# A change to a kernel

A Trainium2 kernel in raw Bass. Each change is traced through the code before it is run; then its result is given, and at the end why.

## The inputs

From the reference program:

~~~python
D_MODEL = 1024
BATCH = 1
SEQ = 128
DEPTH = 1
DEC_BATCH = 1
DEC_SEQ = 128
PAST_LEN = 128
GRID_W = 64
POOL_WIDTH = 512
POOL_GROUPS = 4
POOL_GROUP_DIM = POOL_WIDTH // POOL_GROUPS
POOL_WINDOWS = (2, 4, 8, 16)
RWKV_WIDTH = 512
RWKV_HEAD_SIZE = 64
RWKV_HEADS = RWKV_WIDTH // RWKV_HEAD_SIZE
DECAY_LORA = 64
AAA_LORA = 64
GATE_LORA = 128
N_EXPERTS = 32
TOP_K = 4
D_FF = 1024
SWIGLU_ALPHA = 1.702
SWIGLU_LIMIT = 7.0
RMS_EPS = 1e-6
GN_EPS = 1e-5 * RWKV_HEAD_SIZE
N_MOD = 6
OFF_R = POOL_WIDTH
OFF_MERGE = OFF_R + 3 * RWKV_WIDTH + 2 * DECAY_LORA + 2 * AAA_LORA + GATE_LORA
IN_COLS = OFF_MERGE + 2 * D_MODEL
SHIFT_COLS = OFF_MERGE - OFF_R
kernel_name = "pool_birwkv7_moe_prefix_dit"
~~~

The reference program's inputs, by name, type and shape:

~~~text
x_prompt: float32 [1, 128, 1024]
x_sample: float32 [1, 128, 1024]
state_fwd: float32 [1, 1, 8, 64, 64]
state_bwd: float32 [1, 1, 8, 64, 64]
c: float32 [1, 1024]
c_ctx: float32 [1024]
w_mod: float32 [1, 1024, 6144]
b_mod: float32 [1, 6144]
norm_mix_w: float32 [1, 1024]
w_in: float32 [1, 1024, 4480]
b_merge: float32 [1, 2048]
pool_w: float32 [1, 4, 128, 128]
pool_scale: float32 [1, 512]
w_pool_out: float32 [1, 512, 1024]
shift_mu: float32 [1, 1920]
decay_w0: float32 [1, 2, 512]
decay_w2: float32 [1, 2, 64, 512]
iclr_a0: float32 [1, 2, 512]
iclr_a2: float32 [1, 2, 64, 512]
gate_w2: float32 [1, 128, 512]
k_k: float32 [1, 512]
k_a: float32 [1, 512]
r_k: float32 [1, 8, 64]
ln_x_w: float32 [1, 512]
ln_x_b: float32 [1, 512]
w_rwkv_out: float32 [1, 512, 1024]
w_o: float32 [1, 1024, 1024]
norm_ffn_w: float32 [1, 1024]
router_w: float32 [1, 1024, 32]
router_b: float32 [1, 32]
expert_w_gu: float32 [1, 32, 1024, 2048]
expert_b_gu: float32 [1, 32, 2048]
expert_w_down: float32 [1, 32, 1024, 1024]
expert_b_down: float32 [1, 32, 1024]
norm_final_w: float32 [1024]
~~~

## The kernel

This version passes the check below. Parts that the changes do not touch are left out, as marked.

~~~python
import concourse.bass as bass
from concourse import mybir
from contextlib import ExitStack
F32 = mybir.dt.float32
I32 = mybir.dt.int32
U32 = mybir.dt.uint32
ALU = mybir.AluOpType
ACT = mybir.ActivationFunctionType
AX = mybir.AxisListType
P = 128
D = 1024
T = 128
NS = 2
TT = NS * T
KT = D // P
POOLW = 512
RW = 512
NT = RW // P
# ... lines 19 to 24 left out
NE = 32
FF = 1024
SLOTS = 64
EXTRA = 16
# ... lines 29 to 89 left out
CHUNKS, AT = front_chunks()
# ... lines 91 to 99 left out
def trunk_kernel(nc, A, O, scratch):
    ctx = ExitStack()
    sems = {}
    def S(name):
        if name not in sems:
            sems[name] = ctx.enter_context(nc.semaphore(name))
        return sems[name]
# ... lines 107 to 109 left out
    ident = sb("ident", [P, P])
    ones = sb("ones", [P, P])
    upp = sb("upp", [P, P])
# ... lines 113 to 121 left out
    iota2 = sb("iota2", [P, P])
    eidx = sb("eidx", [P, P])
    iota3 = sb("iota3", [P, 3])
# ... lines 125 to 142 left out
    grow = rows_a[0:4 * NS * KT, :]
    x = sb("x", [P, NS, D])
    stat = sb("stat", [P, 8])
    hnT = sb("hnT", [P, KT, TT])
    pr = sb("pr", [P, RTILES, TT])
    raw = sb("raw", [P, 4, TT])
# ... lines 149 to 155 left out
    fin = sb("fin", [P, 2, NT])
    gate = sb("gate", [P, NT, TT])
    corr = sb("corr", [P, NT, TT])
    pmT = sb("pmT", [P, 4, TT])
# ... lines 160 to 177 left out
    mrow_b = pmT[:].rearrange("p c t -> p (c t)").rearrange("p (g n) -> p g n", g=4)
# ... lines 179 to 186 left out
    mt6 = hnT[:].rearrange("p k t -> p (k t)").rearrange("p (s d i t) -> p s d i t", s=NS, d=2, i=2 * NT)
    s0p = hnT[:, 0:4, :].rearrange("p k t -> p (k t)").rearrange("p (i h v) -> p i h v", i=2 * NT, h=2)
# ... lines 189 to 194 left out
    xn = ring[:, 8, :].rearrange("p (s c) -> p s c", s=NS)
    junk = ring[:, 9, :].rearrange("p (s c) -> p s c", s=NS)
    bfin = raw[:].rearrange("p c t -> p (c t)").rearrange("p (d q t) -> p d q t", d=2, q=NT)
    bkt = pr[:, 0:8, :].rearrange("p c t -> p (c t)").rearrange("p (j d c) -> p j d c", j=2, d=2)
# ... lines 199 to 206 stand in the diff
    sqj = [(gate, kk)[i // 4][:, i % 4, :] for i in range(8)]
    ms = kt_[:].rearrange("p d s c t -> p (d s c t)").rearrange("p (m t) -> p m t", m=KT)
    gbc = pr[:, 0:8, :].rearrange("p m t -> p (m t)").rearrange("p (s c) -> p s c", s=NS)
    bgu = area[:, 0:512]
# ... lines 211 to 214 left out
    rtw = sb("rtw", [P, KT, NE])
    rtb = sb("rtb", [NE, 1])
    xg = gate[:].rearrange("p c t -> p (c t)")[:, 0:512].rearrange("p (k h s) -> p k h s", k=4, h=2)
    xgt = raw[:].rearrange("p c t -> p (c t)")[:, 0:512]
    quad = sb("quad", [P, NE])
    gsb = gate[:].rearrange("p c t -> p (c t)")[:, 512:1024]
    sgb = corr[:].rearrange("p c t -> p (c t)")[:, 0:512]
    lcb = corr[:].rearrange("p c t -> p (c t)")[:, 512:1024]
    act_ = pmT[:].rearrange("p c t -> p (c t)")[:, 0:512]
    actT = pmT[:].rearrange("p c t -> p (c t)")[:, 512:1024].rearrange("p (j h s) -> p j h s", j=4, h=2)
    ysb = [kk[:].rearrange("p c t -> p (c t)")[:, 0:512], raw[:].rearrange("p c t -> p (c t)")[:, 512:1024]]
    combT = kk[:, 3, :].rearrange("p (s t) -> p s t", s=NS)
    pwt = kk[:].rearrange("p c t -> p (c t)")[:, 512:768].rearrange("p (i t) -> p i t", i=NS)
    p2 = vt[:, 0, 0:256].rearrange("p (i s) -> p i s", i=NS)
# ... lines 229 to 231 left out
    top8 = sb("top8", [P, NS, 8])
    idx8 = sb("idx8", [P, NS, 8], U32)
    idxf = sb("idxf", [P, NS, 8])
    tw = sb("tw", [P, NS, 4])
    twn = sb("twn", [P, NS, 4])
    sel = sb("sel", [P, NS, NE])
    comb = sb("comb", [P, NS, NE])
    tick = sb("tick", [P, 1])
    rank = sb("rank", [P, NS, NE])
# ... lines 241 to 244 left out
    cnt = sb("cnt", [NE, 8])
    fl = sb("fl", [NE, 3])
    posc = sb("posc", [NE, 3])
    oh16 = sb("oh16", [NE, 3, EXTRA])
    e16 = sb("e16", [NE, 2, EXTRA])
    item = sb("item", [1, ITEMS + 1], I32)
    base = sb("base", [P, ITEMS])
    fstat = sb("fstat", [P, 4])
    more = sb("more", [P, 2, CW])
    msf, x1f, prf, xf = (a[:].rearrange(r) for a, r in ((kt_, "p d s c t -> p (d s c t)"), (hnT, "p k t -> p (k t)"),
# ... lines 255 to 259 left out
    banks = [ctx.enter_context(nc.psum_tensor(f"bank{i}", [P, 512], F32)) for i in range(8)]
    def ring_in(c):
        n = CHUNKS[c][2]
        rt = min(KT, CW // n)
        return ring[:, slot_of(c), 0:rt * n].rearrange("p (k n) -> p k n", k=rt)
# ... lines 265 to 268 left out
        return banks[2 + u % 2][:, 0:TT]
    MODA_BANK = (5, 7)
    CUM_BANK = (4, 5, 6, 7, 4, 5, 4, 5)
    U_BANK = ((4, 5), (6, 7), (4, 5), (6, 7))
# ... lines 273 to 280 stand in the diff
    def _(sp):
        sp.dma_start(x[:, 0, :], A["x_prompt"][0]).then_inc(S("x_in"), 16)
        sp.dma_start(x[:, 1, :], A["x_sample"][0]).then_inc(S("x_in"), 16)
        def rows(dst, at, ap, n, s):
# ... lines 285 to 293 left out
        def chunk(c):
# ... lines 295 to 297 left out
            sp.dma_start(ring_in(c), src).then_inc(S(f"slot{slot_of(c)}_full"), 16)
# ... lines 299 to 310 left out
        def next_chunk(c):
            name_, count = freed(c)
            sp.wait_ge(S(name_), count)
# ... lines 314 to 344 left out
        def once_half(u, i):
            src = unit_src(FIRST if u in ONCE[FIRST] else SECOND, u)
            if u == 3 and i == 0:
                for j in range(2):
                    sp.dma_start(once[u][i][j], src[:, 1024 * j:1024 * (j + 1)]).then_inc(S(f"slot{2 * u + 1}_full"), 16)
            else:
                dst = {2: (area[:, 1024:3072], x1f), 3: (None, xf), 4: (msf, prf[:, 0:CW]), 5: (more[:, 0, :], more[:, 1, :])}[u][i]
                sp.dma_start(dst, src[:, CW * i:CW * (i + 1)]).then_inc(S(f"slot{2 * u + 1}_full"), 16)
        once_half(5, 0)
        once_half(5, 1)
        sp.wait_ge(S("y_mm"), 1)
        for c in (AT["PO", 0], AT["PO", 1], AT["RO", 0]):
            chunk(c)
        sp.wait_ge(S("u_mm"), 4)
        for i in range(2):
            chunk(AT["WO", i])
        expert_unit(0, 2)
        sp.wait_ge(S("y_mm"), 2)
        chunk(AT["RO", 1])
# ... lines 364 to 367 left out
        sp.wait_ge(S("rout_mm"), 8)
        expert_unit(0, 4)
        sp.wait_ge(S("rout_used"), KT)
        expert_unit(0, 1)
# ... lines 372 to 377 stand in the diff
        first_half(0, 1)
        once_half(4, 0)
        sp.wait_ge(S("wo_used"), 8)
# ... lines 381 to 392 stand in the diff
                expert_unit(e, u)
        def after(e, units, of):
            for u in units:
                sp.wait_ge(S("chunk_used"), NU * e + u + 1)
# ... lines 397 to 410 left out
        sp.wait_ge(S("late_dve"), DONE["items"])
        n_items = sp.value_load(item[0:1, ITEMS:ITEMS + 1], min_val=NE, max_val=NE + EXTRA)
# ... lines 413 to 419 left out
    def _(pool):
        g = nc.gpsimd
        n = [0]
        def step(ins):
            n[0] += 1
            ins.then_inc(S("pool_step"), 1)
            pool.wait_ge(S("pool_step"), n[0])
        def signal(ins, name, count):
            ins.then_inc(S(name), 1)
            pool.wait_ge(S(name), count)
# ... lines 430 to 482 left out
        pool.wait_ge(S("front_mm"), AFTER["rk"])
# ... lines 484 to 491 left out
        pool.dma_start(scratch.rearrange("g s (k p) -> (g s k) p", p=P), grow).then_inc(S("gates_out"), 16)
# ... lines 493 to 499 left out
        for s in range(NS):
            pool.dma_start(gbc[:, s, :], scratch[0, s:s + 1, :].to_broadcast([P, D])).then_inc(S("gbc_in"), 16)
        for s in range(NS):
            pool.dma_start(scale2[:, s, :], scratch[2, s:s + 1, :].to_broadcast([P, D])).then_inc(S("mod_in"), 16)
        for s in range(NS):
            pool.dma_start(shift2[s], scratch[3, s:s + 1, :].to_broadcast([P, D])).then_inc(S("mod_in"), 16)
        for h in range(2):
            pool.dma_start(gt2[1][h * SLOTS:(h + 1) * SLOTS, :],
                           scratch[1, 1:2, h * 512:(h + 1) * 512].to_broadcast([SLOTS, 512])).then_inc(S("gt2_in"), 16)
# ... lines 509 to 511 left out
        for h in range(2):
            pool.dma_start(gt2[0][h * SLOTS:(h + 1) * SLOTS, :],
                           scratch[1, 0:1, h * 512:(h + 1) * 512].to_broadcast([SLOTS, 512])).then_inc(S("gt2_in"), 16)
# ... lines 515 to 519 left out
    def _(pe):
        mm = nc.tensor.matmul
        tr = nc.tensor.transpose
        pe.wait_ge(S("consts_ready"), IDENT)
        pe.wait_ge(S("rows_a_in"), 96)
        tr(banks[0][:, 0:96], rows_a[:], ident[0:96, 0:96]).then_inc(S("front_mm"), 1)
# ... lines 526 to 556 left out
        tr(banks[0][:, 128:183], rows_b[:], ident[0:55, 0:55]).then_inc(S("front_mm"), 1)
# ... lines 558 to 580 left out
        mm(banks[5][:, :], ones[:], pband[:].rearrange("p g t -> p (g t)"), start=True, stop=True).then_inc(S("front_mm"), 1)
# ... lines 582 to 631 left out
        def cum(i):
# ... lines 633 to 635 left out
            name, count = (("gate_ready", 1), ("gate_ready", 2), ("s0_ready", 1), ("a_ready", 4),
                           ("cum_used", 1), ("cum_used", 2), ("cum_used", 5), ("cum_used", 6))[i]
            pe.wait_ge(S(name), count)
# ... lines 639 to 656 left out
        def u_mats(s, d):
            n = 2 * s + d
            pe.wait_ge(S("scan_ops_ready"), s + 1)
            name, count = (("cum_used", 8), ("kk_ready", 1), ("umat_ev", 2), ("umat_ev", 4))[n]
            pe.wait_ge(S(name), count)
# ... lines 662 to 922 left out
        def grow_turn():
            pe.wait_ge(S("gcol_ready"), 1)
            pe.wait_ge(S("bk_ready"), 4)
            tr(banks[6][0:64, 0:P], gcol[:].rearrange("p g s k -> p (g s k)"), ident[:]).then_inc(S("late_mm"), 1)
# ... lines 927 to 961 left out
        last.then_inc(S("late_mm"), 1)
# ... lines 963 to 976 left out
        for q in range(NT):
            last = mm(banks[5][32 * q:32 * q + 32, 0:TT], hsum[:], raw[:, q, :], start=True, stop=True)
        last.then_inc(S("late_mm"), 1)
        branch("PO", pmT, "pout_mm", range(2, 4))
# ... lines 981 to 985 left out
        last.then_inc(S("late_mm"), 1)
        branch("PO", pmT, "pout_mm", range(4, KT))
        pe.wait_ge(S("yn_ready"), 1)
        pe.wait_ge(S("router_in"), 32)
        for k in range(KT):
            last = mm(banks[7][0:NE, 0:NS], rtw[:, k, :], modb[:, 1, k, :], start=(k == 0), stop=(k == KT - 1))
        last.then_inc(S("late_mm"), 1)
        branch("RO", kk, "rout_mm", range(KT))
        pe.wait_ge(S("late_dve"), DONE["shift"])
        mm(banks[7][:, NE:NE + NS * NE], ones[0:NE, :], lg[0:NE, :, :].rearrange("p s e -> p (s e)"), start=True, stop=True).then_inc(S("late_mm"), 1)
        def x1_turn(c):
# ... lines 997 to 1010 stand in the diff
            return mm(banks[j][:, :], ident[:], x[:, s, h * 512:(h + 1) * 512], start=True, stop=True)
        pe.wait_ge(S("rout_used"), KT)
        for c in range(4):
            arrived(pe, AT["WO", c])
            for s in range(NS):
                n = 2 * c + s
# ... lines 1017 to 1023 stand in the diff
                    x1_turn(c - 1)
            if c == 1:
# ... lines 1026 to 1051 stand in the diff
                    c = 2 * jj + i
                    last = tr(banks[6][:, c * P:(c + 1) * P], xgt[:, 2 * P * jj + i:2 * P * (jj + 1):2], ident[:])
            last.then_inc(S("xgT_done"), 1)
        G, L, DN = banks[4], banks[5], banks[7]
        def up_bias(b, r):
            for h in range(2):
                q = slice((r + h) * NE, (r + h + 1) * NE)
                last = mm(b[h * SLOTS:(h + 1) * SLOTS, :], sele[q, :], bgu[q, :], start=True, stop=False)
            return last
        pe.wait_ge(S("bgu_in"), 64)
        pe.wait_ge(S("sele_ready"), 1)
# ... lines 1063 to 1075 stand in the diff
            mm(banks[7][:, 128:128 + EXTRA], ones[0:NE, :], e16[:, 1, :], start=True, stop=True)
            pe.wait_ge(S("late_dve"), DONE["comb"])
            for s in range(NS):
                for h in range(2):
                    last = mm(banks[7][h * SLOTS:h * SLOTS + NE, 256 + s * T:256 + (s + 1) * T], comb[:, s, :], ident[:], start=True, stop=True)
            last.then_inc(S("late_mm"), 1)
        def down_bias():
            pe.wait_ge(S("late_dve"), DONE["combT"])
            for s in range(NS):
                for h in range(2):
                    r = slice(h * SLOTS, h * SLOTS + NE)
                    mm(banks[2 * s + h][:, :], combT[r, s, :], bdg[r, s, :], start=False, stop=True, skip_group_check=True)
# ... lines 1088 to 1091 left out
        def up_part(u, b, j, w):
            for i in range(2):
                for h in range(2):
                    last = mm(b[h * SLOTS:(h + 1) * SLOTS, :], xg[:, 2 * (u % 2) + i, u // 2, :], w(u, i, j)[:, h * 512:(h + 1) * 512],
# ... lines 1096 to 1101 left out
        def expert(it, skipped, outside=()):
            pe.wait_ge(S("xg_ready"), it + 1)
            for u in range(GU_UNITS):
                if u in outside:
# ... lines 1106 to 1111 stand in the diff
                    up_part(u, L, 1, w).then_inc(S("chunk_used"), 1)
            last.then_inc(S("g_mm"), 1)
            for u in range(2, GU_UNITS):
                up_part(u, L, 1, from_once if u in outside else from_ring).then_inc(S("chunk_used"), 1)
            pe.wait_ge(S("sel_ready"), it + 2)
            gather()
            pe.wait_ge(S("act_ready"), it + 1)
            for i in range(4):
                last = tr(G[:, i * P:(i + 1) * P], act_[:, i::4], ident[:])
            last.then_inc(S("actT_done"), 1)
            pe.wait_ge(S("pw_ready"), it + 1)
            for s in range(NS):
                last = tr(L[:, s * T:(s + 1) * T], pw[:, s, :], ident[:])
            last.then_inc(S("pwt_done"), 1)
            pe.wait_ge(S("xgt_ready"), it + 2)
            gather_turn()
# ... lines 1128 to 1162 left out
        pe.wait_ge(S("late_dve"), DONE["items"])
# ... lines 1164 to 1167 left out
    def _(act):
        af = nc.scalar.activation
        act.wait_ge(S("x_in"), 32)
        act.wait_ge(S("consts_ready"), IDENT)
        for s in range(NS):
            af(junk[:, s, :], x[:, s, :], ACT.Square, accum_out=stat[:, s:s + 1]).then_inc(S("sq_done"), 1)
        act.wait_ge(S("sq_done"), 2)
        af(stat[:, 2:4], stat[:, 0:2], ACT.Sqrt, bias=epsr[:], scale=1.0 / D).then_inc(S("rms1_ready"), 1)
        act.wait_ge(S("prm_ready"), 1)
        af(csig[:].rearrange("p s k -> p (s k)"), prm[:, 0:16], ACT.Sigmoid).then_inc(S("csig_ready"), 1)
        for g in range(2):
            act.wait_ge(S("moda_mm"), MC * (g + 1))
            af(mrow_a[:, g, :], banks[MODA_BANK[g]][:, 0:TT], ACT.Copy).then_inc(S("mrow_ready"), 1)
        act.wait_ge(S("front_mm"), AFTER["xnT"])
        act.wait_ge(S("moda_ready"), 1)
        for k in range(4):
            for s in range(NS):
                o = (k % 2) * TT + s * T
                last = af(hnT[:, k, s * T:(s + 1) * T], banks[1 + k // 2][:, o:o + T], ACT.Identity,
                          bias=moda[:, 0, k, s:s + 1], scale=moda[:, 1, k, s:s + 1])
            last.then_inc(S("hna_ready"), 1)
        def raw_out(n):
# ... lines 1190 to 1192 left out
            af(raw[:, n % 4, :], banks[n % 2][:, 0:TT], ACT.Copy).then_inc(S("raw_copied"), 1)
        def b_out(r):
            act.wait_ge(S("modb_mm"), MC * (r + 1))
            af(mrow_b[:, r, :], unit_bank(2 * r), ACT.Copy).then_inc(S("fill_used"), 1)
        def b_turn_out(r):
            act.wait_ge(S("modbt_mm"), r + 1)
            af(modt[:, r, :, :].rearrange("p (j h) s -> p h j s", h=2),
               unit_bank(2 * r + 1).rearrange("p (h j s) -> p h j s", h=2, j=MG)[:, :, :, 0:NS], ACT.Copy).then_inc(S("fill_used"), 1)
        def merge_out(m):
# ... lines 1202 to 1204 left out
            af(merge[:, m, :], unit_bank(m), ACT.Sigmoid, bias=prm[:, 80 + m:81 + m]).then_inc(S("fill_used"), 1)
# ... lines 1206 to 1208 left out
        def iclr_out(j):
            d = j // 2
            act.wait_ge(S("a_done"), min(j + 1, 2))
            for q in range(2 * (j % 2), 2 * (j % 2) + 2):
                last = af(aa[:, d, q, :], banks[4 + j][:, (q % 2) * TT:(q % 2 + 1) * TT], ACT.Sigmoid,
                          bias=prb[:, 19 + 4 * d + q:20 + 4 * d + q])
            last.then_inc(S("a_ready"), 1)
        def gate_out(j):
            act.wait_ge(S("front_mm"), AFTER["gate0"] + j)
            af(gate[:, 2 * j:2 * j + 2, :].rearrange("p c t -> p (c t)"), banks[4 + j][:, :], ACT.Copy).then_inc(S("gate_ready"), 1)
        def cum_out(i):
# ... lines 1220 to 1228 left out
            af(bt[:, d, s, 2 * t2:2 * t2 + 2, :], incl, ACT.Exp, scale=DECAY).then_inc(S("cum_used"), 1)
# ... lines 1230 to 1245 left out
        act.wait_ge(S("front_mm"), AFTER["s0"])
        af(s0t[:].rearrange("p i v -> p (i v)"), banks[6][:, :], ACT.Copy).then_inc(S("s0_ready"), 1)
# ... lines 1248 to 1260 left out
        act.wait_ge(S("front_mm"), AFTER["norm"])
# ... lines 1262 to 1273 left out
        for s in range(NS):
            af(utok[:, s, :], banks[s][:, :], ACT.Copy).then_inc(S("utok_ready"), 1)
        for s in range(NS):
            act.wait_ge(S("front_mm"), AFTER["vt0"] + s)
            af(vt[:, s, :], banks[6 + s][:, :], ACT.Copy).then_inc(S("vt_ready"), 1)
# ... lines 1279 to 1282 left out
        act.wait_ge(S("front_mm"), AFTER["pooled"])
        for j in range(2):
            af(pooled[:, 2 * j:2 * j + 2, :].rearrange("p g t -> p (g t)"), banks[6 + j][:, :], ACT.Copy).then_inc(S("pooled_ready"), 1)
        merge_out(2)
        merge_out(3)
        def states_out(j):
            act.wait_ge(S("rkk_ready"), 1)
            for d in range(2):
                act.wait_ge(S("bk_done"), 2 * j + d + 1)
                af(bkt[:, j, d, :], banks[6 + d][:, :], ACT.Copy).then_inc(S("bk_ready"), 1)
        states_out(0)
        act.wait_ge(S("front_mm"), AFTER["mixed"])
# ... lines 1295 to 1303 left out
        def m5_out(n):
            act.wait_ge(S("m5_mm"), n + 1)
            af(mt5[:, n, :, :].rearrange("p q t -> p (q t)"), banks[n % 2][:, 0:TT], ACT.Copy).then_inc(S("m5_ev"), 1)
# ... lines 1307 to 1319 left out
        def m6_out(s, d):
            act.wait_ge(S("m6_mm"), 2 * s + d + 1)
            af(mt6[HI, s, d, :, :].rearrange("p i t -> p (i t)"), banks[d][HI, :], ACT.Copy).then_inc(S("m6_ev"), 1)
        def x6_out(s, d):
# ... lines 1324 to 1329 left out
            af(dst, ps.rearrange("p (i t) -> p i t", i=2 * NT), ACT.Copy, scale=-1.0).then_inc(S("x6_ev"), 1)
        def z_out(s, d):
# ... lines 1332 to 1336 left out
            af(zs[:, d, :, :].rearrange("p i v -> p (i v)"), banks[d][:, :], ACT.Copy, scale=-1.0).then_inc(S("z_ev"), 1)
        def u_out(s, d):
# ... lines 1339 to 1344 left out
            af(us[:, d, :, :, :].rearrange("p q h v -> p (q h v)"), banks[d][:, :], ACT.Copy).then_inc(S("u_ev"), 1)
# ... lines 1346 to 1361 left out
        for h in range(2):
            r = slice(h * HS, (h + 1) * HS)
            for dd in range(2):
                last = af(so[r, dd * NT:(dd + 1) * NT, :], banks[2 + dd][r, :].rearrange("p (q k) -> p q k", q=NT)[:, :, r], ACT.Copy)
# ... lines 1366 to 1371 left out
                act.dma_start(O[2 + dd][0, 0].rearrange("(q h) v k -> h v q k", h=2)[h],
                              so[h * HS:(h + 1) * HS, dd * NT:(dd + 1) * NT, :]).then_inc(S("stored"), 16)
        act.wait_ge(S("late_mm"), AFTER["var"])
        act.wait_ge(S("y_evac"), 2)
# ... lines 1376 to 1382 stand in the diff
            af(sqj[n], x[:, s, 256 * c:256 * (c + 1)], ACT.Square, accum_out=sqp[:, s, c:c + 1]).then_inc(S("sq_done"), 1)
            if c and s == 0:
                x1_out(c - 1)
# ... lines 1386 to 1403 stand in the diff
            gathered_out(it + 2)
            act.wait_ge(S("pwt_done"), it + 1)
            af(pwt.rearrange("p s t -> p (s t)"), banks[5][:, 0:TT], ACT.Copy).then_inc(S("pwt_ready"), 1)
            gather_turn_out(it + 2)
        with act.Fori(0, NE - 1) as it:
            expert(it)
        act.wait_ge(S("late_dve"), DONE["items"])
        n_items = act.value_load(item[0:1, ITEMS:ITEMS + 1], min_val=NE, max_val=NE + EXTRA)
        with act.Fori(NE - 1, n_items) as it:
            expert(it)
        af(fstat[:, 2:4], stat[:, 6:8], ACT.Sqrt, bias=epsr[:], scale=1.0 / D).then_inc(S("sq_done"), 1)
        for s in range(NS):
            act.wait_ge(S(("scattered_ctx", "scattered_lat")[s]), n_items)
            for h in range(2):
                af(hnT[:, 2 * (2 * s + h):2 * (2 * s + h) + 2, :].rearrange("p k t -> p (k t)"), banks[2 * s + h][:, :], ACT.Square,
                   accum_out=stat[:, 2 * s + h:2 * s + h + 1]).then_inc(S("sq_done"), 1)
            act.wait_ge(S("sum_ready"), s + 1)
            af(fstat[:, 2 + s:3 + s], fstat[:, s:s + 1], ACT.Sqrt, bias=epsr[:], scale=1.0 / D).then_inc(S("rms3_ready"), 1)
# ... lines 1422 to 1425 left out
    def _(dve):
        v = nc.vector
        MUL, ADD, SUB = ALU.mult, ALU.add, ALU.subtract
        n = [0]
        def step(ins):
            n[0] += 1
            ins.then_inc(S("dve_step"), 1)
        def sync():
            dve.wait_ge(S("dve_step"), n[0])
        def own(ins):
            step(ins)
            sync()
        def last_of(name, count):
            dve.wait_ge(S(name), count)
# ... lines 1440 to 1443 left out
        dve.wait_ge(S("front_mm"), AFTER["prmT"])
# ... lines 1445 to 1447 left out
        for s in range(NS):
            v.tensor_scalar(xn[:, s, :], x[:, s, :], stat[:, s:s + 1], None, MUL).then_inc(S("xn_ready"), 1)
# ... lines 1450 to 1455 left out
        dve.wait_ge(S("front_mm"), AFTER["prbT"])
# ... lines 1457 to 1463 left out
        v.tensor_scalar(kam[:], prb[:, 31:35], -1.0, 1.0, MUL, ADD).then_inc(S("prb_ready"), 1)
# ... lines 1465 to 1470 left out
        v.scalar_tensor_tensor(moda[:, 1, :, :], moda[:, 1, :, :], 1.0, col(prm[:, 64:72], NS), ADD, MUL).then_inc(S("moda_ready"), 1)
        last_of("moda_ready", 1)
        dve.wait_ge(S("front_mm"), AFTER["xnT"])
# ... lines 1474 to 1483 left out
        v.tensor_scalar(tri[:, 1, 0:T], mqr[:, 1, 1, :], rowlo[:], -1.0, ADD, ADD).then_inc(S("tri_ready"), 1)
        dve.wait_ge(S("front_mm"), AFTER["pcnt"])
# ... lines 1486 to 1489 left out
        v.tensor_tensor(pband[:], pband[:], bc(ident[:], 4), SUB).then_inc(S("pband_ready"), 1)
# ... lines 1491 to 1522 left out
        for i in range(4):
            dve.wait_ge(S("z_done"), i % 2 + 1)
            v.tensor_tensor(sig[:, i // 2, i % 2, :], banks[4 + i][:, :], w0row[:, i // 2, :], ADD).then_inc(S("zb_ready"), 1)
# ... lines 1526 to 1531 left out
        v.tensor_tensor(corr[:], kk[:], kk[:], MUL).then_inc(S("ksq_ready"), 1)
# ... lines 1533 to 1545 left out
        dve.wait_ge(S("front_mm"), AFTER["inorm"])
# ... lines 1547 to 1563 left out
        v.tensor_copy(tick[:], ones[:, 0:1]).then_inc(S("fin_ready"), 1)
# ... lines 1565 to 1567 left out
        for i in range(4):
            dve.wait_ge(S("umat_mm"), i + 1)
            dve.wait_ge(S("cum_done"), 8)
            for h in range(2):
                v.tensor_tensor(Um[:, 8 * i + 4 * h:8 * i + 4 * h + 4, :], banks[U_BANK[i][h]][:].rearrange("p (i t) -> p i t", i=4),
                                bc(upp[:], 4), MUL).then_inc(S("umat_ev"), 1)
# ... lines 1574 to 1585 left out
        dve.wait_ge(S("front_mm"), AFTER["rk"])
# ... lines 1587 to 1648 left out
        def y_out(s):
            dve.wait_ge(S("y_mm"), s + 1)
            v.tensor_tensor(kk[:, :, s * T:(s + 1) * T], banks[0][:].rearrange("p (q t) -> p q t", q=NT),
                            corr[:, :, s * T:(s + 1) * T], ADD).then_inc(S("y_evac"), 1)
        y5_out(0)
        y5_out(1)
        dve.wait_ge(S("late_mm"), AFTER["grow"])
        v.tensor_copy(grow, banks[6][0:64, 0:P]).then_inc(S("grow_ready"), 1)
# ... lines 1657 to 1671 left out
        dve.wait_ge(S("late_mm"), AFTER["mean"])
# ... lines 1673 to 1677 left out
        v.tensor_tensor(raw[:], kk[:], kk[:], MUL).then_inc(S("ysq_ready"), 1)
        dve.wait_ge(S("gstd_ready"), 1)
        v.reciprocal(hst, hst).then_inc(S("istd_ready"), 1)
        def merge_pool(m):
            dve.wait_ge(S("pout_mm"), m + 1)
            v.tensor_tensor(ms[:, m, :], merge[:, m, :], banks[m % 4][:, 0:TT], MUL).then_inc(S("pout_used"), 1)
        for m in range(4):
            merge_pool(m)
        dve.wait_ge(S("late_mm"), AFTER["istd"])
# ... lines 1687 to 1695 left out
        dve.wait_ge(S("late_mm"), AFTER["shift"])
        own(v.tensor_scalar(cnt[:, 4:4 + NS], banks[7][0:NE, 0:NS], rtb[:, 0:1], None, ADD))
        for s in range(NS):
            last = v.tensor_scalar(lg[0:NE, s, :], ident[0:NE, 0:NE], cnt[:, 4 + s:5 + s], None, MUL)
            if s == 0:
                step(last)
        last.then_inc(S("late_dve"), 1)
        for s in range(NS):
            last = v.tensor_tensor(rws[:, s, :, :], rtw[:], modb[:, 2, :, s].unsqueeze(2).to_broadcast([P, KT, NE]), MUL)
            if s == 0:
                step(last)
        last.then_inc(S("late_dve"), 1)
        last_of("yn_ready", 1)
        last_of("pout_used", KT)
        for m in range(KT):
            dve.wait_ge(S("rout_mm"), m + 1)
            own(v.tensor_tensor(gate[:, m % 4, :], merge[:, KT + m, :], banks[m % 4][:, 0:TT], MUL))
            v.tensor_tensor(ms[:, m, :], ms[:, m, :], gate[:, m % 4, :], ADD).then_inc(S("rout_used"), 1)
        dve.wait_ge(S("late_mm"), AFTER["shiftb"])
# ... lines 1715 to 1721 stand in the diff
        dve.wait_ge(S("gbc_in"), 32)
        for c in range(4):
            for s in range(NS):
# ... lines 1725 to 1731 stand in the diff
            if c == 0:
                dve.wait_ge(S("mod_in"), 64)
            if c < 3:
                last_of("wo_used", 2 * c + 2)
                for s in range(NS):
                    step(v.tensor_tensor(x2t[:, s, cs], x[:, s, cs], scale2[:, s, cs], MUL))
        x1_out(3)
        dve.wait_ge(S("sq_done"), 10)
        v.reduce_sum(stat[:, 4:6], sqp, axis=AX.X).then_inc(S("late_dve"), 1)
        last_of("wo_used", 8)
        for s in range(NS):
            step(v.tensor_tensor(x2t[:, s, cs], x[:, s, cs], scale2[:, s, cs], MUL))
        dve.wait_ge(S("rms2_ready"), 1)
        sync()
        v.reciprocal(stat[:, 4:6], stat[:, 6:8]).then_inc(S("late_dve"), 1)
        last_of("late_dve", DONE["r2"])
        def choose(n, e):
            for s in range(NS):
                last = v.tensor_scalar(p2[:, s, :], iota2[:], base[:, bass.ds(n, 1)], rank[:, s, bass.ds(e, 1)], ADD, ALU.is_equal)
            last.then_inc(S("sel_ready"), 1)
        dve.wait_ge(S("late_mm"), AFTER["logits"])
        for s in range(NS):
            step(v.scalar_tensor_tensor(lg[:, s, :], banks[4 + s][:, 0:NE], stat[:, 4 + s:5 + s], cst[:, s, :], MUL, ADD))
        sync()
        for s in range(NS):
            step(v.max(top8[:, s, :], lg[:, s, :]))
        sync()
        for s in range(NS):
            step(v.max_index(idx8[:, s, :], top8[:, s, :], lg[:, s, :]))
        sync()
        own(v.tensor_copy(idxf[:], idx8[:]))
        dve.wait_ge(S("consts_ready"), LISTS)
        def over_choices(ap):
            return ap.unsqueeze(3).to_broadcast([P, NS, 4, NE])
        iot = iota2[:, 0:NE].unsqueeze(1).unsqueeze(1).to_broadcast([P, NS, 4, NE])
# ... lines 1767 to 1791 stand in the diff
        own(v.tensor_tensor(twn[:], tw[:], fstat[:, 2:4].unsqueeze(2).to_broadcast([P, NS, 4]), MUL))
        own(v.tensor_tensor(cw4, oh4, over_choices(twn[:]), MUL))
        v.reduce_sum(comb[:], cw4.rearrange("p s j e -> p s e j"), axis=AX.X).then_inc(S("late_dve"), 1)
        dve.wait_ge(S("gt2_in"), 64)
        last_of("late_dve", DONE["comb"])
        def expert(it, e, nxt):
            dve.wait_ge(S("sel_ready"), it + 1)
            for s in range(NS):
                last = v.tensor_scalar(pw[:, s, :], p2[:, s, :], comb[:, s, bass.ds(e, 1)], None, MUL)
            last.then_inc(S("pw_ready"), 1)
            dve.wait_ge(S("pw_ready"), it + 1)
            dve.wait_ge(S("gathered"), it + 1)
# ... lines 1804 to 1813 left out
            v.scalar_tensor_tensor(act_, lcb, 1.0, sgb, ADD, MUL).then_inc(S("act_ready"), 1)
            dve.wait_ge(S("actT_done"), it + 1)
            v.tensor_copy(actT.rearrange("p j h s -> p (j h s)"), banks[4][:, :]).then_inc(S("actT_ready"), 1)
            dve.wait_ge(S("sele_used"), it + 1)
            expert_row(nxt)
            dve.wait_ge(S("chunk_used"), it * NU + NU)
            v.tensor_tensor(ysb[0], banks[7][:, :], gt2[0], MUL).then_inc(S("ysb_ready"), 1)
# ... lines 1821 to 1828 stand in the diff
        for h in range(2):
            r = slice(h * SLOTS, h * SLOTS + NE)
            step(v.tensor_copy(combT[r, :, :].rearrange("p s t -> p (s t)"), banks[7][r, 256:512]))
        sync()
        v.tensor_copy(tick[:], ones[:, 0:1]).then_inc(S("late_dve"), 1)
        step(v.tensor_copy(item[0:1, NE:NE + EXTRA], banks[7][0:1, 96:96 + EXTRA]))
        step(v.tensor_scalar(base[:, NE:NE + EXTRA], banks[7][:, 128:128 + EXTRA], 1.0, None, ADD))
        own(v.tensor_scalar(item[0:1, ITEMS:ITEMS + 1], banks[7][0:1, 66:67], float(NE), None, ADD))
        v.tensor_copy(tick[:], ones[:, 0:1]).then_inc(S("late_dve"), 1)
        with dve.Fori(MIDDLE, NE - 1) as it:
            expert(it, it, it + 1)
        dve.wait_ge(S("late_dve"), DONE["items"])
        n_items = dve.value_load(item[0:1, ITEMS:ITEMS + 1], min_val=NE, max_val=NE + EXTRA)
# ... lines 1842 to 1846 left out
        for s in range(NS):
            dve.wait_ge(S("sq_done"), 13 + 2 * s)
            v.tensor_tensor(fstat[:, s:s + 1], stat[:, 2 * s:2 * s + 1], stat[:, 2 * s + 1:2 * s + 2], ADD).then_inc(S("sum_ready"), 1)
            dve.wait_ge(S("rms3_ready"), s + 1)
            own(v.reciprocal(fstat[:, 2 + s:3 + s], fstat[:, 2 + s:3 + s]))
            for h in range(2):
                cs = slice(512 * h, 512 * h + 512)
                v.scalar_tensor_tensor(x[:, s, cs], banks[2 * s + h][:, :], fstat[:, 2 + s:3 + s], wfin[h], MUL, MUL).then_inc(S("out_ready"), 1)
# ... lines 1855 to 1876 left out
~~~

## The check

Each version is built for the chip and then run in the instruction-level simulator with its race detector on. The run must end, and the outputs must be finite and agree with the reference within bounds. A version can fail by a data race, a semaphore race, a deadlock, NaN or inf, wrong values, a read of memory that it has not written, or a refusal by the build. The simulator fills memory that was never written with NaN and refuses most reads of bytes that still belong to an earlier tile.

## Change 1, to the kernel above

~~~diff
--- before.py
+++ after.py
@@ -199,8 +199,8 @@
     area = qr[:].rearrange("p d s c k t -> p (d s c k t)")
     merge = ring[:, 2:4, :].rearrange("p g (m t) -> p (g m) t", m=KT)
     x2t = bt[:].rearrange("p d s c t -> p (d s c t)").rearrange("p (s c) -> p s c", s=NS)
-    XT = (2, 3, 6, 7)
-    sqp = raw[:, 2, 0:2 * NT].rearrange("p (s c) -> p s c", s=NS)
+    x1T = [(pmT, raw)[k // 4][:, k % 4, :] for k in range(KT)]
+    sqp = fin[:]
     scale2 = area[:, 1024:3072].rearrange("p (s c) -> p s c", s=NS)
     shift2 = [area[:, 3072:4096], pr[:, 8:12, :].rearrange("p m t -> p (m t)")]
     rws = pr[:, 12:14, :].rearrange("p m t -> p (m t)").rearrange("p (s k e) -> p s k e", s=NS, k=KT)
@@ -273,8 +273,8 @@
     UNITS = [u for r in range(4) for u in (("R", r), ("X", r))] + [("M", m) for m in range(16)]
     AFTER = {n: i + 1 for names in (
         ("prmT", "xnT", "prbT", "pcnt", "gate0", "gate1", "s0", "norm", "inorm", "vt0", "vt1", "rk", "pooled", "mixed"),
-        ("grow", "mean", "var", "istd", "shift", "shiftb", "logits", "rank", "sums", "pos", "list")) for i, n in enumerate(names)}
-    DONE = {n: i + 1 for i, n in enumerate(("shift", "rws", "sqsum", "r2", "sel", "top", "extra", "e16", "comb", "combT", "items"))}
+        ("grow", "mean", "var", "istd", "shift", "shiftb", "logits", "sums", "rank", "count", "pos", "list")) for i, n in enumerate(names)}
+    DONE = {n: i + 1 for i, n in enumerate(("shift", "rws", "sqsum", "r2", "sel", "top", "extra", "comb", "e16", "combT", "items"))}
     IDENT, MASKS, LISTS = 1, 2, 3
     block = ctx.enter_context(nc.Block())
     @block.sync
@@ -372,6 +372,7 @@
         for i in range(2):
             sp.wait_ge(S("wo_mm"), 2 * i + 2)
             chunk(AT["WO", 2 + i])
+        once_half(2, 1)
         sp.wait_ge(S("wo_mm"), 6)
         first_half(0, 0)
         sp.wait_ge(S("wo_mm"), 8)
@@ -381,12 +382,10 @@
         once_half(4, 1)
         sp.wait_ge(S("late_dve"), DONE["r2"])
         once_half(2, 0)
-        sp.wait_ge(S("late_mm"), AFTER["logits"])
-        once_half(2, 1)
-        sp.wait_ge(S("x2_ready"), 2)
-        once_half(3, 0)
         sp.wait_ge(S("late_mm"), AFTER["sums"])
         once_half(3, 1)
+        sp.wait_ge(S("x2_ready"), 4)
+        once_half(3, 0)
         def expert(it, e):
             for u in range(NU):
                 sp.wait_ge(S("chunk_used"), it * NU + (u + 1 - NU))
@@ -997,14 +996,14 @@
             for s in range(NS):
                 pe.wait_ge(S("wo_used"), 2 * c + s + 1)
                 for k in (2 * c, 2 * c + 1):
-                    last = tr(banks[XT[2 * (c % 2) + k % 2]][:, s * T:(s + 1) * T], x[:, s, k * P:(k + 1) * P], ident[:])
+                    last = tr(banks[6 + k % 2][:, s * T:(s + 1) * T], x[:, s, k * P:(k + 1) * P], ident[:])
             last.then_inc(S("x1t_mm"), 1)
         def logits(c):
             pe.wait_ge(S("x1a_ready"), c + 1)
             pe.wait_ge(S("x1d_ready"), c + 1)
             for k in (2 * c, 2 * c + 1):
                 for s in range(NS):
-                    last = mm(banks[4 + s][:, 0:NE], hnT[:, k, s * T:(s + 1) * T], rws[:, s, k, :], start=(k == 0), stop=(k == KT - 1))
+                    last = mm(banks[4 + s][:, 0:NE], x1T[k][:, s * T:(s + 1) * T], rws[:, s, k, :], start=(k == 0), stop=(k == KT - 1))
             return last
         def start_sums(j):
             s, h = j // 2, j % 2
@@ -1017,7 +1016,7 @@
                 if n >= 2:
                     pe.wait_ge(S("wo_used"), n - 1)
                 for k in range(KT):
-                    last = mm(banks[n % 2][:, 0:256], ms[:, k, s * T:(s + 1) * T], ring_in(AT["WO", c])[:, k, :],
+                    last = mm(banks[1 + 2 * (n % 2)][:, 0:256], ms[:, k, s * T:(s + 1) * T], ring_in(AT["WO", c])[:, k, :],
                               start=(k == 0), stop=(k == KT - 1))
                 last.then_inc(S("wo_mm"), 1)
                 if c and s == 0:
@@ -1026,26 +1025,41 @@
                 pe.wait_ge(S("late_dve"), DONE["rws"])
             if c:
                 logits(c - 1)
+            if c == 2:
+                for s in range(NS):
+                    start_sums(2 * s)
         x1_turn(3)
         logits(3).then_inc(S("late_mm"), 1)
-        for j in range(2):
-            start_sums(j)
+        for s in range(NS):
+            last = start_sums(2 * s + 1)
+        last.then_inc(S("late_mm"), 1)
         pe.wait_ge(S("late_dve"), DONE["sel"])
         mm(banks[6][:, 0:2 * NE], upp[:], sel[:].rearrange("p s e -> p (s e)"), start=True, stop=True)
-        mm(banks[6][:, NE:2 * NE], ones[:], sel[:, 0, :], start=False, stop=True, skip_group_check=True)
+        mm(banks[6][:, NE:2 * NE], ones[:], sel[:, 0, :], start=False, stop=True, skip_group_check=True).then_inc(S("late_mm"), 1)
         for s in range(NS):
             last = mm(banks[7][0:NE, 64:65], sel[:, s, :], ones[:, 0:1], start=(s == 0), stop=(s == 1))
         last.then_inc(S("late_mm"), 1)
-        def gather(first=False):
+        def gather():
             for s in range(NS):
-                if first:
-                    if s:
-                        start_sums(2)
-                    pe.wait_ge(S("x2_ready"), s + 1)
                 for h in range(2):
                     last = mm(banks[6][h * SLOTS:(h + 1) * SLOTS, :], p2[:, s, 0:SLOTS], x2t[:, s, h * 512:(h + 1) * 512],
                               start=(s == 0), stop=(s == NS - 1))
             last.then_inc(S("gathered"), 1)
+        def first_gather():
+            for j in range(2):
+                for s in range(NS):
+                    pe.wait_ge(S("x2_ready"), 2 * j + s + 1)
+                    for h in range(2):
+                        last = mm(banks[6][h * SLOTS:(h + 1) * SLOTS, 256 * j:256 * (j + 1)], p2[:, s, 0:SLOTS],
+                                  x2t[:, s, h * 512 + 256 * j:h * 512 + 256 * (j + 1)], start=(s == 0), stop=(s == NS - 1))
+                last.then_inc(S(("first_mm", "gathered")[j]), 1)
+        def first_turn():
+            for j in range(2):
+                pe.wait_ge(S(("first_sb", "xgt_ready")[j]), 1)
+                for i in range(2):
+                    c = 2 * j + i
+                    last = tr(banks[6][:, c * P:(c + 1) * P], xgt[:, 2 * P * j + i:2 * P * (j + 1):2], ident[:])
+                last.then_inc(S(("first_turn", "xgT_done")[j]), 1)
         def gather_turn():
             for jj in range(2):
                 for i in range(2):
@@ -1063,13 +1077,11 @@
         up_bias(L, 2)
         up_bias(G, 0).then_inc(S("sele_used"), 1)
         pe.wait_ge(S("sel_ready"), 1)
-        gather(first=True)
-        start_sums(3).then_inc(S("late_mm"), 1)
-        pe.wait_ge(S("late_dve"), DONE["extra"])
-        mm(banks[7][0:NE, 65:66], upp[0:NE, 0:NE], cnt[:, 1:2], start=True, stop=True).then_inc(S("late_mm"), 1)
-        pe.wait_ge(S("xgt_ready"), 1)
-        gather_turn()
+        first_gather()
+        first_turn()
         def list_mm():
+            pe.wait_ge(S("late_dve"), DONE["extra"])
+            mm(banks[7][0:NE, 65:66], upp[0:NE, 0:NE], cnt[:, 1:2], start=True, stop=True).then_inc(S("late_mm"), 1)
             pe.wait_ge(S("late_dve"), DONE["e16"])
             mm(banks[7][:, 66:67], ones[0:NE, :], cnt[:, 1:2], start=True, stop=True)
             mm(banks[7][:, 96:96 + EXTRA], eidx[0:NE, :], e16[:, 0, :], start=True, stop=True)
@@ -1106,6 +1118,8 @@
                     once_in(u)
                 else:
                     unit_in(it, u, skipped)
+                if u == 1:
+                    pe.wait_ge(S("xg_rest"), 1)
                 w = from_once if u in outside else from_ring
                 last = up_part(u, G, 0, w)
                 if u < 2:
@@ -1376,7 +1390,7 @@
         af(hst, banks[5][:, 0:TT], ACT.Sqrt, bias=epsg[:], scale=1.0 / HS).then_inc(S("gstd_ready"), 1)
         def x1_out(c):
             act.wait_ge(S("x1t_mm"), c + 1)
-            af(hnT[:, 2 * c, :], banks[XT[2 * (c % 2)]][:, 0:TT], ACT.Copy).then_inc(S("x1a_ready"), 1)
+            af(x1T[2 * c], banks[6][:, 0:TT], ACT.Copy).then_inc(S("x1a_ready"), 1)
         for n in range(8):
             c, s = n // 2, n % 2
             act.wait_ge(S("wo_used"), n + 1)
@@ -1386,18 +1400,23 @@
         x1_out(3)
         act.wait_ge(S("late_dve"), DONE["sqsum"])
         af(stat[:, 6:8], stat[:, 4:6], ACT.Sqrt, bias=epsr[:], scale=1.0 / D).then_inc(S("rms2_ready"), 1)
-        act.wait_ge(S("late_dve"), DONE["top"])
-        for s in range(NS):
-            last = af(tw[:, s, :], top8[:, s, 0:4], ACT.Exp, bias=fstat[:, s:s + 1])
-        last.then_inc(S("exp_ready"), 1)
         def gathered_out(n):
             act.wait_ge(S("gathered"), n)
             af(xgt, banks[6][:, :], ACT.Copy).then_inc(S("xgt_ready"), 1)
         def gather_turn_out(n):
             act.wait_ge(S("xgT_done"), n)
             af(xg.rearrange("p k h s -> p (k h s)"), banks[6][:, :], ACT.Copy).then_inc(S("xg_ready"), 1)
-        gathered_out(1)
-        gather_turn_out(1)
+        for j in range(2):
+            act.wait_ge(S(("first_mm", "gathered")[j]), 1)
+            af(xgt[:, 256 * j:256 * (j + 1)], banks[6][:, 256 * j:256 * (j + 1)], ACT.Copy).then_inc(S(("first_sb", "xgt_ready")[j]), 1)
+        for j in range(2):
+            act.wait_ge(S(("first_turn", "xgT_done")[j]), 1)
+            af(xg[:, 2 * j:2 * j + 2, :, :].rearrange("p k h s -> p (k h s)"), banks[6][:, 256 * j:256 * (j + 1)],
+               ACT.Copy).then_inc(S(("xg_ready", "xg_rest")[j]), 1)
+        act.wait_ge(S("late_dve"), DONE["top"])
+        for s in range(NS):
+            last = af(tw[:, s, :], top8[:, s, 0:4], ACT.Exp, bias=fstat[:, s:s + 1])
+        last.then_inc(S("exp_ready"), 1)
         def expert(it):
             act.wait_ge(S("g_ready"), it + 1)
             af(sgb, gsb, ACT.Sigmoid, scale=ALPHA).then_inc(S("sg_ready"), 1)
@@ -1715,7 +1734,7 @@
         step(v.tensor_copy(cst, banks[7][:, NE:NE + NS * NE].rearrange("p (s e) -> p s e", s=NS)))
         def x1_out(c):
             dve.wait_ge(S("x1t_mm"), c + 1)
-            v.tensor_copy(hnT[:, 2 * c + 1, :], banks[XT[2 * (c % 2) + 1]][:, 0:TT]).then_inc(S("x1d_ready"), 1)
+            v.tensor_copy(x1T[2 * c + 1], banks[7][:, 0:TT]).then_inc(S("x1d_ready"), 1)
         def expert_row(e):
             v.tensor_copy(sele, quad[:, bass.ds(e, 1)].to_broadcast([P, SLOTS])).then_inc(S("sele_ready"), 1)
         expert_row(0)
@@ -1725,7 +1744,7 @@
                 i = 2 * c + s
                 dve.wait_ge(S("wo_mm"), i + 1)
                 cs = slice(256 * c, 256 * c + 256)
-                own(v.tensor_tensor(corr[:, i % 4, :], banks[i % 2][:, 0:256], gbc[:, s, cs], MUL))
+                own(v.tensor_tensor(corr[:, i % 4, :], banks[1 + 2 * (i % 2)][:, 0:256], gbc[:, s, cs], MUL))
                 v.tensor_tensor(x[:, s, cs], x[:, s, cs], corr[:, i % 4, :], ADD).then_inc(S("wo_used"), 1)
                 if c and s == 0:
                     x1_out(c - 1)
@@ -1767,25 +1786,22 @@
         own(v.tensor_tensor(oh4, iot, over_choices(idxf[:, :, 0:4]), ALU.is_equal))
         v.reduce_sum(sel[:], oh4.rearrange("p s j e -> p s e j"), axis=AX.X).then_inc(S("late_dve"), 1)
         last_of("late_dve", DONE["sel"])
-        v.scalar_tensor_tensor(x2t[:, 0, :], x2t[:, 0, :], stat[:, 4:5], shift2[0], MUL, ADD).then_inc(S("x2_ready"), 1)
+        def x2_part(s, j):
+            def part(ap):
+                return ap.rearrange("p (h j n) -> p h j n", h=2, j=2)[:, :, j, :]
+            v.scalar_tensor_tensor(part(x2t[:, s, :]), part(x2t[:, s, :]), stat[:, 4 + s:5 + s], part(shift2[s]), MUL, ADD).then_inc(S("x2_ready"), 1)
+        x2_part(0, 0)
         dve.wait_ge(S("late_mm"), AFTER["rank"])
         own(v.scalar_tensor_tensor(rank[:], banks[6][:, 0:2 * NE].rearrange("p (s e) -> p s e", s=NS), 1.0, sel[:], ADD, MUL))
         choose(0, 0)
-        v.scalar_tensor_tensor(x2t[:, 1, :], x2t[:, 1, :], stat[:, 5:6], shift2[1], MUL, ADD).then_inc(S("x2_ready"), 1)
+        x2_part(1, 0)
+        x2_part(0, 1)
+        x2_part(1, 1)
         v.tensor_scalar(fstat[:, 0:2], top8[:, :, 0], -1.0, None, MUL).then_inc(S("late_dve"), 1)
+        dve.wait_ge(S("late_mm"), AFTER["count"])
         own(v.tensor_copy(cnt[:, 0:1], banks[7][0:NE, 64:65]))
         own(v.tensor_scalar(fl[:], thr3[0:NE, :], cnt[:, 0:1], None, ALU.is_lt))
         v.reduce_sum(cnt[:, 1:2], fl[:], axis=AX.X).then_inc(S("late_dve"), 1)
-        dve.wait_ge(S("late_mm"), AFTER["pos"])
-        own(v.tensor_copy(cnt[:, 2:3], banks[7][0:NE, 65:66]))
-        own(v.tensor_scalar(posc[:], iota3[0:NE, :], cnt[:, 2:3], None, ADD))
-        for c in range(3):
-            own(v.tensor_scalar(oh16[:, c, :], iota2[0:NE, 0:EXTRA], posc[:, c:c + 1], fl[:, c:c + 1], ALU.is_equal, MUL))
-        step(v.tensor_tensor(e16[:, 0, :], oh16[:, 0, :], oh16[:, 1, :], ADD))
-        own(v.scalar_tensor_tensor(e16[:, 1, :], oh16[:, 1, :], 2.0, oh16[:, 0, :], MUL, ADD))
-        step(v.tensor_tensor(e16[:, 0, :], e16[:, 0, :], oh16[:, 2, :], ADD))
-        own(v.scalar_tensor_tensor(e16[:, 1, :], oh16[:, 2, :], 3.0, e16[:, 1, :], MUL, ADD))
-        v.tensor_scalar(e16[:, 1, :], e16[:, 1, :], float(SLOTS), None, MUL).then_inc(S("late_dve"), 1)
         dve.wait_ge(S("exp_ready"), 1)
         own(v.reduce_sum(fstat[:, 2:4], tw[:], axis=AX.X))
         own(v.reciprocal(fstat[:, 2:4], fstat[:, 2:4]))
@@ -1821,8 +1837,18 @@
             v.tensor_tensor(ysb[1], banks[7][:, :], gt2[1], MUL).then_inc(S("ysb_ready"), 1)
         with dve.Fori(0, MIDDLE) as it:
             expert(it, it, it + 1)
+        dve.wait_ge(S("late_mm"), AFTER["pos"])
+        own(v.tensor_copy(cnt[:, 2:3], banks[7][0:NE, 65:66]))
+        own(v.tensor_scalar(posc[:], iota3[0:NE, :], cnt[:, 2:3], None, ADD))
+        for c in range(3):
+            own(v.tensor_scalar(oh16[:, c, :], iota2[0:NE, 0:EXTRA], posc[:, c:c + 1], fl[:, c:c + 1], ALU.is_equal, MUL))
+        step(v.tensor_tensor(e16[:, 0, :], oh16[:, 0, :], oh16[:, 1, :], ADD))
+        own(v.scalar_tensor_tensor(e16[:, 1, :], oh16[:, 1, :], 2.0, oh16[:, 0, :], MUL, ADD))
+        step(v.tensor_tensor(e16[:, 0, :], e16[:, 0, :], oh16[:, 2, :], ADD))
+        own(v.scalar_tensor_tensor(e16[:, 1, :], oh16[:, 2, :], 3.0, e16[:, 1, :], MUL, ADD))
+        v.tensor_scalar(e16[:, 1, :], e16[:, 1, :], float(SLOTS), None, MUL).then_inc(S("late_dve"), 1)
         dve.wait_ge(S("bdn_in"), 64)
-        last_of("x2_ready", 1)
+        last_of("x2_ready", 4)
         for s in range(NS):
             step(v.tensor_tensor(bdg[:, s, :], bdn, gt2[s], MUL))
         dve.wait_ge(S("late_mm"), AFTER["list"])
~~~

### Trace

1. The diff in order:
 - `x1T` is new, over `pmT` and `raw`. `sqp` moves to `fin`. `XT` goes.
 - `AFTER` and `DONE` are reordered: "sums" before "rank", new "count", "comb" before "e16".
 - SP: `once_half(2, 1)` moves up. `once_half(3, 1)` now precedes `once_half(3, 0)`, which waits `x2_ready` 4.
 - PE: x1 transposes go to banks 6 and 7, WO products to banks 1 and 3, sums are started in pairs, `first_gather` and `first_turn` work in halves of bank 6, the "pos" product moves into `list_mm`, and `xg_rest` is added.
 - ACT: half copies of bank 6, with the Exp moved after them.
 - DVE: bank indices follow, `x2_part` runs in four pieces, and the e16 block moves behind the `MIDDLE` loop.

2. Do the `late_mm` counts match? PE increments: logits, then `start_sums(3)` = sums, the `ones` product = rank, the 64:65 product = count, then pos and list in `list_mm`. That is the table order after shiftb. `late_dve`: sel 5, top 6, extra 7, comb 8, e16 9, combT 10, items 11. DVE emits top and extra, then comb after the weights, then e16 after `Fori(0, MIDDLE)`. The counts agree.

3. Do the WO banks collide with the early sums? Product n writes bank 1 or 3, and n≥2 waits `wo_used` n-1, which covers the DVE read of n-2. At c=2, `start_sums(0)` and `start_sums(2)` write banks 0 and 2 from columns 0:512. Product n=5 waited `wo_used` 4, so c=0 and c=1 are final for both streams. `start_sums(1)` and `start_sums(3)` write banks 1 and 3 after `x1_turn(3)` waited `wo_used` 8. `rout_used` KT freed banks 0 to 3 beforehand. Ordered.

4. Is one pair of x1 banks enough? `x1_turn(1)` writes banks 6 and 7 during c=2. Before it, at c=1, `logits(0)` waited `x1a_ready` 1 and `x1d_ready` 1, the increments of the copies out. The same holds for turns 2 and 3. Bank 7 held the `cst` source. That copy is a `step`, and the first `own` of the WO loop waits for it before `wo_used` rises. Closed.

5. Who else holds `x1T`'s bytes? k=0..3 are `pmT`, last read by PO products earlier in PE's order; k=4..7 are `raw`, read by the variance product before that. Squares go to `gate` and `kk`, so neither is touched. Later, `xgt` = `raw` 0:512 covers `x1T[4]` and `x1T[5]`; ACT writes it after `first_mm`, which follows `logits(3)`, and matmuls complete in program order. `fin` is `[P, 2, 4]`, matching `sqp[:, s, c:c+1]`. Its earlier readers are left out.

6. SP loads. `once_half(2, 1)` fills `x1f`, which is `hnT`, after `wo_mm` 4; x1 no longer lives there. `once_half(3, 1)` overwrites `x`. Its readers are the sums (waited directly), the x2 multiplies and ACT's squares; `DONE["r2"]` was waited just before and comes after `sq_done` 10 and the `sync()`. `once_half(3, 0)` waits for all four x2 parts. `once_in` is left out, so its sensitivity to half order cannot be read.

7. x2 parts: the order is (0,0), (1,0), (0,1), (1,1), counts 1 to 4. `first_gather` waits `2 * j + s + 1`: 1, 2, 3, 4. The part view with h=2, j=2, n=256 covers columns 512h+256j to +256, exactly the matmul slice. Every value is written before it is read.

8. Deadlock? ACT's Exp now sits after `xgT_done`. PE needs `x2_ready` 4 and `sel_ready` 1, both emitted by DVE before it waits `exp_ready`. The e16 block waits "pos", whose product needs only "extra", already given before the loop. `list_mm`'s call site is left out, but nothing printed closes a cycle. `xg_rest` rises once and every later expert's wait for 1 passes.

9. Accumulation in the split gather: half j=0 opens with start=True on partitions 0:64 and 64:128, then s=1 adds. Half j=1 opens with start=True again and clears the written bits of the whole bank, but j=0's group is complete and its data stay. No value is lost that way.

10. Who else touches bank 6 during j=1? After the last j=0 product `first_mm` becomes 1. PE goes on to `banks[6][h * SLOTS:(h + 1) * SLOTS, 256:512]`, waiting only for `x2_ready` 3 and 4, which are DVE's. ACT, released by `first_mm`, runs `af(xgt[:, 0:256], banks[6][:, 0:256], ACT.Copy)`. Columns differ, but bank 6 and all four quadrants are shared. Does any wait order the two? PE waits for `first_sb` only in `first_turn`, after both halves are written. ACT waits only `first_mm`. Nothing orders them.

11. Is that allowed when the bytes are disjoint? The Trainium skill's page "PSUM — Partial Sum Buffer" says a TensorE write and a ScalarE read in one bank and 32-partition quadrant collide even at disjoint columns, with an error raised rather than a stall, and that guarding must be by bank and quadrant. So the disjoint halves do not close the suspicion.

12. The pattern recurs. In `first_turn`, j=0 waits `first_sb` 1 and transposes into `banks[6][:, 0:256]`, while ACT may be in its j=1 copy of `banks[6][:, 256:512]`, started by `gathered`. Then j=1 waits `xgt_ready` 1 and writes columns 256:512 while ACT, released by `first_turn`, copies 0:256 into `xg`. These are three unordered write/read pairs on one bank. The version before gave each whole-bank write a wait for the whole-bank copy.

13. Weighing: counts, buffers and x1 banks hold. The bank 6 halves are unordered on every schedule as far as the waits go. The earliest is the j=1 gather against ACT's first half copy, since `first_mm` releases ACT just as PE starts j=1. The expectation is a report of a PSUM bank conflict, counted as a data race, before any output is compared. The remaining doubt is whether the detector looks at banks or only at bytes, plus the unseen lines.

Verdict before the run: it fails with a data race (chance of passing: 17 in 100).

### Result

The version failed with a data race.

~~~text
PsumBankConflict: PSUM bank conflict (core 0): Activation READ(bank6) and the earlier PE WRITE(bank6) both use PSUM bank 6, partitions 0-31, and nothing orders them: the earlier instruction is PE instruction #1315 and engine Activation is only synchronized with PE instructions through #1314.
Prior Instruction I-2311 :  PE Matmult wait:S[x2_ready]>=3 out=[dt.float32@bank6_set+256:[[512, 64], [1, 256]]] in=[dt.float32@bt_set+256:[[2048, 128], [1, 256]], dt.float32@vt_set:[[1024, 128], [1, 64]]] start_tensor_calc=True stop_tensor_calc=False tile_size=(128, 64) tile_position=(0, 0) 
Current Instruction I-3429 : ACT Activation wait:S[first_mm]>=1 out=[dt.float32@raw_set:[[1024, 128], [1, 256]]] in=[dt.float32@bank6_set:[[512, 128], [1, 256]], 0, 1, 0] func=ActivationFunctionType.Copy  update:S[first_sb]++1
~~~

## Trying a fix

Steps 10 to 12 found this: PE #1315 is the first j=1 matmul, I-2311, and ACT's I-3429 knows PE only through #1314. The halves need separate banks; bank 7 serves once DVE's `cnt` read precedes `x2_ready` 3, which keeps the overlap.

~~~diff
--- before.py
+++ after.py
@@ -1051,5 +1051,5 @@
                     pe.wait_ge(S("x2_ready"), 2 * j + s + 1)
                     for h in range(2):
-                        last = mm(banks[6][h * SLOTS:(h + 1) * SLOTS, 256 * j:256 * (j + 1)], p2[:, s, 0:SLOTS],
+                        last = mm(banks[6 + j][h * SLOTS:(h + 1) * SLOTS, 256 * j:256 * (j + 1)], p2[:, s, 0:SLOTS],
                                   x2t[:, s, h * 512 + 256 * j:h * 512 + 256 * (j + 1)], start=(s == 0), stop=(s == NS - 1))
                 last.then_inc(S(("first_mm", "gathered")[j]), 1)
@@ -1059,5 +1059,5 @@
                 for i in range(2):
                     c = 2 * j + i
-                    last = tr(banks[6][:, c * P:(c + 1) * P], xgt[:, 2 * P * j + i:2 * P * (j + 1):2], ident[:])
+                    last = tr(banks[6 + j][:, c * P:(c + 1) * P], xgt[:, 2 * P * j + i:2 * P * (j + 1):2], ident[:])
                 last.then_inc(S(("first_turn", "xgT_done")[j]), 1)
         def gather_turn():
@@ -1409,8 +1409,8 @@
         for j in range(2):
             act.wait_ge(S(("first_mm", "gathered")[j]), 1)
-            af(xgt[:, 256 * j:256 * (j + 1)], banks[6][:, 256 * j:256 * (j + 1)], ACT.Copy).then_inc(S(("first_sb", "xgt_ready")[j]), 1)
+            af(xgt[:, 256 * j:256 * (j + 1)], banks[6 + j][:, 256 * j:256 * (j + 1)], ACT.Copy).then_inc(S(("first_sb", "xgt_ready")[j]), 1)
         for j in range(2):
             act.wait_ge(S(("first_turn", "xgT_done")[j]), 1)
-            af(xg[:, 2 * j:2 * j + 2, :, :].rearrange("p k h s -> p (k h s)"), banks[6][:, 256 * j:256 * (j + 1)],
+            af(xg[:, 2 * j:2 * j + 2, :, :].rearrange("p k h s -> p (k h s)"), banks[6 + j][:, 256 * j:256 * (j + 1)],
                ACT.Copy).then_inc(S(("xg_ready", "xg_rest")[j]), 1)
         act.wait_ge(S("late_dve"), DONE["top"])
@@ -1796,9 +1796,9 @@
         choose(0, 0)
         x2_part(1, 0)
+        dve.wait_ge(S("late_mm"), AFTER["count"])
+        own(v.tensor_copy(cnt[:, 0:1], banks[7][0:NE, 64:65]))
         x2_part(0, 1)
         x2_part(1, 1)
         v.tensor_scalar(fstat[:, 0:2], top8[:, :, 0], -1.0, None, MUL).then_inc(S("late_dve"), 1)
-        dve.wait_ge(S("late_mm"), AFTER["count"])
-        own(v.tensor_copy(cnt[:, 0:1], banks[7][0:NE, 64:65]))
         own(v.tensor_scalar(fl[:], thr3[0:NE, :], cnt[:, 0:1], None, ALU.is_lt))
         v.reduce_sum(cnt[:, 1:2], fl[:], axis=AX.X).then_inc(S("late_dve"), 1)
~~~

Each half now keeps one bank from gather to `xg`, and `first_sb` or `xgt_ready` orders its transposes after its copy. The `own` copy of the count ends before `x2_ready` 3, so bank 7 is free for the second gather. The count product precedes the gather on PE, so the moved wait closes no cycle. The remaining risk is a left-out early writer of bank 7, the place where `list_mm` is called, or another fault that this report hid. Chance of passing: 77 in 100.

The patched version passed the check.

The run confirms that, with a bank for each half, the check reports neither the first pair nor a second fault; the patched version was not run on a chip. The patch cures the fault and keeps the gather of one half beside the copy of the other. It adds an order on DVE: `x2_part(0, 1)` now waits for the count product and for the `own` copy. The halves did not strictly need separate banks: waits could order them within bank 6, but would give up the overlap. No run tested a hunk alone.

## Why change 1 failed

The two accesses in the message, at columns 256:512 and 0:256, show the rule: two engines on one bank and one group of partitions need an order, whatever columns they use. The Trainium skill's "PSUM — Partial Sum Buffer" measures the same pairing as a hardware collision, so where the two accesses overlap in time on a chip, the error can be raised and the copy can read wrong data. Before the change, the whole-bank `gather` was followed by the `xgt_ready` wait, so PE could not write bank 6 again until ACT's copy had ended.

The trace in hindsight. Steps 10 and 11 decided it. The result settles step 13's doubt: the detector looks at banks and partitions, not at bytes alone. The two further pairs in step 12 follow from the printed waits, but the message does not name them and no run showed them; the patched version has neither. Steps 5, 6 and 8 left the earlier readers of `fin`, the body of `once_in` and the call of `list_mm` open, since those lines are left out. Step 6 also takes `xf` to be `x`, although the end of the line that defines it is not printed. Its list of the readers of `x` leaves out the x1 transposes, which precede the last sums on PE, and DVE's WO additions, which `wo_used` 8 orders before those sums.

To carry over. When a change lets two engines use different columns of one PSUM bank, as when PE fills one half while ACT copies the other, check that their accesses are ordered by bank and 32-partition quadrant, because disjoint columns do not separate them. If a part moves to another bank, check that the accesses of other engines to that bank are ordered against the new ones.
